# A change to a kernel

A Trainium2 kernel in raw Bass. Each change is traced through the code before it is run; then its result is given, and at the end why.

## The inputs

From the reference program:

~~~python
D_MODEL = 1024
BATCH = 1
SEQ = 256
DEPTH = 2
HEAD_DIM = 64
POOL_WIDTH = D_MODEL // 4
POOL_WINDOWS = (2, 4, 8, 16)
N_POOL_GROUPS = len(POOL_WINDOWS)
POOL_GROUP_DIM = POOL_WIDTH // N_POOL_GROUPS
CONV_WIDTH = (3 * D_MODEL) // 8
CONV_KERNEL = 31
SGU_WIDTH = D_MODEL - POOL_WIDTH - CONV_WIDTH
SGU_HEADS = SGU_WIDTH // HEAD_DIM
CHUNK = 128
D_MIX = POOL_WIDTH + CONV_WIDTH + SGU_WIDTH
D_IN = POOL_WIDTH + 2 * CONV_WIDTH + 2 * SGU_WIDTH
D_FF = ((8 * D_MODEL // 3 + 127) // 128) * 128
N_EXPERTS = 8
TOP_K = 2
D_FF_EXPERT = 7 * D_MODEL // 2
N_MOD = 6
EPS = 1e-6
CTX_LEN = 256
GRID_W = 64
HG_WIDTH = D_MODEL // 2
HG_DIM = 128
HG_HEADS = HG_WIDTH // HG_DIM
CHUNK_2 = 64
DA_WIDTH = D_MODEL // 4
DA_HEADS = 4
DA_V = DA_WIDTH // DA_HEADS
DA_QK = DA_V // 2
DA_QK_WIDTH = DA_HEADS * 2 * DA_QK
Q_BLOCK = 128
ROPE_THETA = 10000.0
ROPE_AXIS_DIM = DA_QK // 2
FT_WIDTH = D_MODEL // 4
FT_GROUPS = 4
MIX_WIDTH = HG_WIDTH + DA_WIDTH + FT_WIDTH
def setup_inputs(seed=0):
    out = dict(first_inputs(seed))
    for name, value in second_inputs(seed + 1).items():
        if name != "x":
            out[name + "_2"] = value
    return out
def setup_inputs(seed=0):
    import zlib
    import numpy as np
    out = dict(_drawn_inputs(seed))
    spreads = {}
    factors = {'conv_b': 5.903,
     'conv_ln_b': 4.011,
     'router_b': 4.011,
     'norm_g_2': 3.037,
     'hg_lb_logits_2': 8.0,
     'hg_onorm_2': 8.0,
     'da_subln_2': 8.0}
    for name, (base, spread) in spreads.items():
        noise = np.random.default_rng([zlib.crc32(name.encode()), seed]).standard_normal(out[name].shape)
        drawn = base * np.exp(spread * noise) if base else spread * noise
        out[name] = __import__('jax').numpy.asarray(drawn.astype(out[name].dtype))
    for name, factor in factors.items():
        out[name] = (out[name] * factor).astype(out[name].dtype)
    return out
~~~

## The kernel

This version passes the check below. Parts that the changes do not touch are left out, as marked.

~~~python
import math
from contextlib import ExitStack
import numpy as np
import concourse.bass as bass
from concourse import mybir
ALU = mybir.AluOpType
ACT = mybir.ActivationFunctionType
F32 = mybir.dt.float32
U8 = mybir.dt.uint8
I32 = mybir.dt.int32
AX_X = mybir.AxisListType.X
P = 128
# ... lines 13 to 29 left out
SLOTS = 4
# ... lines 31 to 38 left out
class Count:
    def __init__(self):
        self.n, self.k, self.per, self.it = {}, {}, {}, None
    def up(self, sem, by=1):
        s = id(sem)
        if self.it is None:
            self.n[s] = self.n.get(s, 0) + by
            return self.n[s]
        assert s in self.per, sem
        self.k[s] = self.k.get(s, 0) + by
        return self.it * self.per[s] + (self.n.get(s, 0) + self.k[s])
    def at(self, sem):
        s = id(sem)
        now = self.n.get(s, 0) + self.k.get(s, 0)
        return now if self.it is None else self.it * self.per[s] + now
    def begin(self, it, *per):
        self.it, self.per, self.k = it, {id(s): n for s, n in per}, {}
    def end(self, passes):
        for s, n in self.per.items():
            assert self.k.get(s, 0) == n, (self.k.get(s, 0), n)
            self.n[s] = self.n.get(s, 0) + n * passes
# ... lines 60 to 67 stand in the diff
def cover_tiles(T):
    return [(0, t) for t in range(4)] if T == 4 else [(b, t) for t in range(2) for b in range(2)]
def cover_turn(T):
# ... lines 71 to 87 left out
for _r in range(ROUNDS):
    for _k in range(KC):
        for _q, (_bh, _, _, _) in enumerate(strips_of(_r)):
            LAST_READ[gu_slot(_bh, _k)] = (_r, _k, _q)
LAST_READ = {at: n for n, at in LAST_READ.items()}
def shape_constants():
# ... lines 94 to 107 left out
    for g, w in enumerate(POOL_WINDOWS):
# ... lines 109 to 137 left out
def program(nc, a, out, stages):
    ctx = ExitStack()
    with ctx:
        def sb(name, shape, dt=F32):
            return ctx.enter_context(nc.sbuf_tensor("sb_" + name, shape, dt))
        def sem(name):
            return ctx.enter_context(nc.semaphore(name))
        ring = [sb(f"weights{j}", [P, KC, 512]) for j in range(SLOTS)]
        x = sb("x", [P, 4, D])
        hT = sb("hT", [P, KC, 512])
        mixT = sb("mixT", [P, KC, 512])
        xn = sb("xn", [P, 2, D])
        gate_bc = sb("gate_bc", [P, 2, D])
        ident = sb("ident", [P, P])
        ones = sb("ones", [P, P])
        later = sb("later", [P, P])
        eye = sb("eye", [P, STRIP])
        mask_words = sb("mask_words", [P, 2 * (LEVELS - STRIP_LEVEL) * STRIP // 4], I32)
        masks = mask_words[:, :].bitcast(U8).rearrange("p (d l t) -> p d l t", d=2, l=LEVELS - STRIP_LEVEL)
        cols = sb("cols", [P, 310])
        conv_cols = sb("conv_cols", [P, 2 * CC, TAPS])
# ... lines 159 to 164 stand in the diff
        gcol = sb("gcol", [P, 2, 2, 2, KC])
        rope = sb("rope", [P, TX, 2, 32])
        st = sb("stats", [P, 64])
        eps = sb("eps", [P, 1])
        free_marks = sb("free_marks", [1, 16])
        arena = sb("arena", [P, 16384])
        def view(off, *shape):
            n = int(np.prod(shape))
            names = "abcd"[:len(shape)]
            v = arena[:, off:off + n]
            if len(shape) > 1:
                v = v.rearrange(f"p ({' '.join(names)}) -> p {' '.join(names)}",
                                **{c: s for c, s in zip(names[1:], shape[1:])})
            return v
# ... lines 179 to 197 left out
        def ff_space(T):
            n = FFC * T * P
            return view(0, FFC, T * P), view(n, 2, T * P)
# ... lines 201 to 206 stand in the diff
        diag_moe = view(15360, KC, P)
        moe_ring = ring + [view(4096 * j, KC, 512) for j in range(3)]
        hT_flat = hT[:, :, :].rearrange("p k t -> p (k t)")
        mix_flat = mixT[:, :, :].rearrange("p k t -> p (k t)")
# ... lines 211 to 223 left out
        ctx_n = part(mix_flat, 0, TX, D)
        gate_rows = gate_bc[:, 0, 0:512]
        pick = part(mix_flat, 2048, TX, CAP)
        pick_w = part(mix_flat, 2240, TX, 2 * P)
        iota = part(mix_flat, 2752, 2 * P)
        pick_wT = part(mix_flat, 3008, 2, TX, P)
        router = part(mix_flat, 3520, KC, E_)
        router_bias = part(mix_flat, 3584, E_)
        rt = part(mix_flat, 3600, 31, TX, E_)
        flag = sb("overflow", [P, 1], I32)
# ... lines 234 to 245 left out
        state = part(mix_flat, 1024, 2, HEADS, P)
        dqk = part(mix_flat, 0, 4, 512)
# ... lines 248 to 260 left out
        wT = part(mix_flat, 0, 2, 4, P)
        od_tok = part(mix_flat, 1024, 4, 256)
        od_square = part(mix_flat, 0, 2, 256)
        rope_tmp = view(10240, 2, 512)
        row_par = sb("row_par", [P, 320])
        onorm, subln = row_par[:, 0:P], row_par[:, P:P + 64]
        lam4 = row_par[:, 192:320]
        psum = ctx.enter_context(nc.psum_tensor("banks", [P, 8, 512], F32))
# ... lines 269 to 274 left out
        cols_ready = sem("cols_ready")
        cond_cleared = sem("cond_cleared")
        cond_ready = sem("cond_ready")
# ... lines 278 to 283 stand in the diff
        gate_ready = sem("gate_ready")
        x_ready = sem("x_ready")
        ss_ready = sem("ss_ready")
# ... lines 287 to 314 left out
        hb_done = sem("hb_done")
# ... lines 316 to 353 left out
        landed2 = [sem(f"second_landed{j}") for j in range(SLOTS)]
        freed2 = [sem(f"second_freed{j}") for j in range(SLOTS)]
        def landed_of(L):
            return landed if L < 2 else landed2
        def freed_of(L):
            return freed if L < 2 else freed2
        def cond_of(L, s):
            return 0 if L < 2 else 1 + s
# ... lines 362 to 367 stand in the diff
            return (144 if M == 2 and g < 2 else 0) + 48 * g
        def ff_banks(u, T):
            if T == 4:
# ... lines 371 to 434 left out
        def start_x(L):
            return sum(2 * T_OUT[m] for m in stages if m < L) + (TX if L >= 2 else 0)
# ... lines 437 to 453 left out
        DOWN = [(n, kb) for n in range(2) for kb in range(3)]
        T_IN = [2, 2, 4, 4]
        T_OUT = [2, 2, 4, 2]
        slot_k1024 = [w.rearrange("p k n -> p (k n)").rearrange("p (k n) -> p k n", n=D)
                      for w in [r[:, :, :] for r in ring] + moe_ring[SLOTS:]]
        slot_k2048 = [r[:, :, :].rearrange("p k n -> p (k n)").rearrange("p (k n) -> p k n", n=2048) for r in ring]
        slot_gu = [w.rearrange("p k (h n) -> p k h n", h=2) for w in slot_k1024]
        @block.sync
        def _(sp):
# ... lines 463 to 469 left out
            def claim(j, it=0, step=0):
                frd = freed_of(L)[j]
                sp.wait_ge(frd, it + (c.at(frd) + step + 1))
            turn = [0, 0]
            def next_slot():
                g = int(L >= 2)
                turn[g] += 1
                return (turn[g] - 1) % SLOTS
            def plain(src):
# ... lines 479 to 481 left out
                for lo, hi in ((0, h), (h, k)):
                    sp.dma_start(ring[j][:, lo:hi, 0:src.shape[2]], src[:, lo:hi, :]).then_inc(landed_of(L)[j], 16)
                c.up(freed_of(L)[j])
# ... lines 485 to 490 stand in the diff
                            .then_inc(landed_of(L)[j], 16)
                    c.up(freed_of(L)[j])
            def ffn(gate, up, down):
                with_gu, with_down = mods_of_ffn(L)
                for b in range(11):
                    j = next_slot()
                    claim(j)
                    sp.dma_start(ring[j][:, :, 0:GU], gate[:, :, b * GU:(b + 1) * GU]).then_inc(landed_of(L)[j], 16)
                    sp.dma_start(ring[j][:, :, GU:512], up[:, :, b * GU:(b + 1) * GU]).then_inc(landed_of(L)[j], 16)
                    c.up(freed_of(L)[j])
                    mods(with_gu[b])
                for s, (n, kb) in enumerate(DOWN):
                    plain(down[:, kb * 8:min(kb * 8 + 8, FFC), n * 512:(n + 1) * 512])
                    mods(with_down[s])
            def moe(batch):
                def expert(e):
                    for s in range(21):
                        j, rank = s % 7, s // 7
                        claim(j, e * 3, rank)
                        if s == SLOTS:
                            sp.wait_ge(x_ready, start_x(1) + TX)
                        if s < 14:
                            u, half = divmod(s, 2)
                            for h, w in enumerate((moe_gate, moe_up)):
                                sp.dma_start(slot_gu[j][:, :, h, :],
                                             w[bass.ds(e, 1), :, 4 * half:4 * half + 4, u * 512:(u + 1) * 512])\
                                    .then_inc(landed_of(L)[j], 16)
                        else:
                            lo = 4 * (s - 14)
                            for h in range(2):
                                sp.dma_start(slot_k1024[j][:, 2 * h:2 * h + 2, :],
                                             moe_down[bass.ds(e, 1), :, lo + 2 * h:lo + 2 * h + 2, :])\
                                    .then_inc(landed_of(L)[j], 16)
# ... lines 524 to 532 left out
                for j in range(7):
                    c.up(freed_of(L)[j], 3 * E_)
                return None if batch else over
            for n, name in enumerate(("c", "c_2", "c_ctx_2")):
# ... lines 537 to 551 left out
            def late_consts():
# ... lines 553 to 555 left out
                for l in range(2):
                    for n, name in enumerate(("sgu_ln_g", "sgu_ln_b")):
# ... lines 558 to 571 left out
            for L in stages:
                if L < 2:
                    M, groups = mods_of_mixer(L)
                    with_in = [(M, 4 * g + r) for g in groups for r in range(4)]
                    for s, (lo, w) in enumerate(C1_COLS):
                        if s == SLOTS:
                            mods(with_in[:1])
                        plain(w_in1[L][:, :, lo:lo + w])
                        if L == 0 and s == SLOTS - 1:
# ... lines 581 to 586 left out
                else:
                    l = L - 2
                    for j, lo in enumerate(C2_COLS[:SLOTS]):
# ... lines 590 to 602 left out
                    for lo in C2_COLS[SLOTS:]:
# ... lines 604 to 626 left out
        def _(pe):
# ... lines 628 to 633 left out
            def pay(bank):
                while owed:
                    tag(pe.matmul(psum[0:1, bank, 510:512], ones[:, 0:1], ones[:, 0:2], start=True, stop=True))
            def transpose(dst, src, n=P):
                return pe.transpose(dst, src, ident[0:n, 0:n])
            turns = [0, 0]
            def take(L):
                g = int(L >= 2)
                j = turns[g] % SLOTS
# ... lines 643 to 648 stand in the diff
                    for q in range(4):
                        k = 2 * r + kk
                        mm = pe.matmul(psum[32 * q:32 * q + 32, bank, :], cond[:, k, :],
                                       slot_k2048[j][:, kk, q * 512:(q + 1) * 512], start=(k == 0), stop=(k == KC - 1))
                        if (kk, q) != (1, 3):
# ... lines 654 to 659 stand in the diff
            def mods_turn(M, g, bank):
                pe.wait_ge(rows_copied, c.up(rows_copied))
                for q in range(4):
                    lo = turned_at(M, g) + 12 * q
                    ins = pe.matmul(psum[:, bank, lo:lo + 12], rows[:, q * P:(q + 1) * P], strip_sel[:, :],
# ... lines 665 to 677 left out
            def turn_tile(t, bank, src=None):
                pe.wait_ge(xn_ready, c.up(xn_ready))
                for k in range(KC):
                    tr = transpose(psum[:, bank + k // 4, (k % 4) * P:(k % 4 + 1) * P],
                                   (xn[:, t % 2, :] if src is None else src)[:, k * P:(k + 1) * P])
# ... lines 683 to 688 left out
            def project_T(L, chunks, T, place, sem):
# ... lines 690 to 697 left out
                owed.append(freed_of(L)[j])
            def project(L, j, w, tiles, place, sem):
# ... lines 700 to 706 left out
                owed.append(freed_of(L)[j])
            def mixer1(L):
# ... lines 709 to 711 left out
                M, groups = mods_of_mixer(L)
# ... lines 713 to 745 left out
                mods_turn(M, groups[0], 3)
# ... lines 747 to 767 left out
            def out_proj1(L):
# ... lines 769 to 787 left out
                M, groups = mods_of_mixer(L)
                if len(groups) > 1:
                    mods_turn(M, groups[1], 3)
# ... lines 791 to 797 left out
                owed.append(freed_of(L)[w[0]])
# ... lines 799 to 819 left out
            def mixer2(L):
# ... lines 821 to 899 left out
                for d in range(2):
# ... lines 901 to 909 left out
                    owed.append(freed_of(L)[j])
# ... lines 911 to 914 left out
                owed.append(freed_of(L)[j])
# ... lines 916 to 925 left out
                owed.append(freed_of(L)[j])
# ... lines 927 to 930 left out
                owed.append(freed_of(L)[j])
# ... lines 932 to 943 left out
                def turn_gates(n):
                    for d, t in enumerate(SCAN[n]):
# ... lines 946 to 952 left out
                def near(d, dst, k, q):
                    for h in range(HEADS):
                        for b in range(4):
                            at = slice(h * P + STRIP * b, h * P + STRIP * (b + 1))
# ... lines 957 to 991 left out
                def outputs(n, d):
# ... lines 993 to 1000 left out
                    for h in range(HEADS):
                        at = slice(h * P, (h + 1) * P)
# ... lines 1003 to 1009 left out
                for n, step in enumerate(SCAN):
# ... lines 1011 to 1043 left out
            def ffn(L, T):
                ffT, _ = ff_space(T)
                with_gu, with_down = mods_of_ffn(L)
# ... lines 1047 to 1054 stand in the diff
                        mods_turn(*waiting.pop(0), 7)
                _, hb_tok = cover_space(T)
                hidden = c.at(hb_done)
                js = [take(L) for _ in range(cover_loads(T))]
                for n, (b, t) in enumerate(cover_tiles(T)):
# ... lines 1060 to 1069 left out
                    if t == T - 1:
                        owed.append(freed_of(L)[js[b]])
                for loads in with_gu[:len(js)]:
                    ride(loads)
                first_u = 2 * len(js)
                for b in range(len(js), 11):
                    j = take(L)
                    for cc in range(2):
                        u = 2 * b + cc
                        n = u - first_u
                        if n < 2:
                            pe.wait_ge(hb_done, hidden + (2 * n + 2 if T == 4 else n + 1))
                        else:
                            pe.wait_ge(hb_done, hidden + 4 + n - 1)
                        for half, dst in enumerate(ff_banks(u, T)):
# ... lines 1085 to 1093 left out
                        if n == 0:
                            pe.wait_ge(hb_done, hidden + 4)
                            for at, (first, t) in enumerate(cover_tiles(T)):
                                for h in range(2):
                                    lo = (2 * first + h) * T * P + t * P
                                    tr = transpose(psum[:, 4 + lo // 512, lo % 512:lo % 512 + P],
# ... lines 1100 to 1105 stand in the diff
                        if s == 0:
                            pe.wait_ge(cover_copied, c.up(cover_copied))
                        else:
# ... lines 1109 to 1111 left out
                c.up(hb_done, 4 + FFC - first_u)
                last_hidden = c.at(hb_done)
                gated = T_OUT[L]
                for s, (n, kb) in enumerate(DOWN):
                    j = take(L)
                    kn = min(8, FFC - 8 * kb)
                    if n == 0 and kb == 2:
                        pe.wait_ge(hb_done, last_hidden)
                    for t in range(T):
                        if n == 0 and kb == 0 and t == 2:
                            pe.wait_ge(hb_done, last_hidden - 1)
                        if T == 4 and n == 1 and kb == 0 and t >= 2:
                            pe.wait_ge(y_gated, gated + t - 1)
                        bank = down_bank(T, n, t)
                        for k in range(kn):
                            mm = pe.matmul(psum[:, bank, :], ffT[:, 8 * kb + k, t * P:(t + 1) * P], ring[j][:, k, :],
# ... lines 1128 to 1135 left out
                            mm.then_inc(down_done, 1)
                        else:
                            tag(mm)
# ... lines 1139 to 1144 stand in the diff
                    turn_tile(1, 4)
                    tile_in()
                    tile_in()
# ... lines 1148 to 1156 left out
            def route_positions():
                pe.wait_ge(selected, c.up(selected))
                sel = [rt[:, SEL, t, :] for t in range(TX)]
                pe.matmul(psum[:, 7, 0:E_], later[:, :], sel[0], start=True, stop=True)
                pe.matmul(psum[:, 7, E_:2 * E_], ones[:, :], sel[0], start=True, stop=False)
                pe.matmul(psum[:, 7, E_:2 * E_], later[:, :], sel[1], start=False, stop=True)
                pe.matmul(psum[:, 7, 2 * E_:3 * E_], ones[:, :], sel[0], start=True, stop=False)
                pe.matmul(psum[:, 7, 2 * E_:3 * E_], ones[:, :], sel[1], start=False, stop=True).then_inc(positions, 1)
# ... lines 1165 to 1176 left out
            def scatter(done=scattered):
                if done is scattered:
# ... lines 1179 to 1182 left out
                for t in range(TX):
                    for ab in range(2):
                        for n in range(2):
                            rows = slice(64 * n, 64 * n + 64)
# ... lines 1187 to 1189 left out
            def moe(batch):
# ... lines 1191 to 1193 left out
                def expert(first=False, last=False):
                    here = set()
                    def arrived(n):
                        if n not in here:
                            here.add(n)
                            pe.wait_ge(landed[n % 7], c.up(landed[n % 7], 32))
                    def gate_up(r):
                        for k in range(KC):
                            for q, (bh, g, lo, w) in enumerate(strips_of(r)):
# ... lines 1203 to 1208 left out
                                if (r, k, q) in LAST_READ:
                                    done = freed[LAST_READ[r, k, q] % 7]
                                    if (k, q) == (KC - 1, 3):
                                        owed.append(done)
# ... lines 1213 to 1215 left out
                    def turn(r):
# ... lines 1217 to 1224 left out
                    def down(s):
                        j = (14 + s) % 7
                        arrived(14 + s)
                        def part_of(q, bank, k, g, n, start, stop):
                            lo = (GROUPS * (k // 2) + g) * GROUP
                            return pe.matmul(psum[32 * q:32 * q + 32, bank, :], ex_ff[:, k % 2, lo:lo + GROUP],
# ... lines 1231 to 1239 left out
                        else:
                            mm.then_inc(ex_y_done, 1)
                            owed.append(freed[j])
                    for r in range(ROUNDS):
# ... lines 1244 to 1247 left out
                        if r:
                            turn(r - 1)
# ... lines 1250 to 1253 left out
                    for s in range(7):
                        down(s)
                        if s == 0:
                            turn(ROUNDS - 1)
                        if s == 3 and not last:
# ... lines 1259 to 1262 left out
                    if not last:
# ... lines 1264 to 1281 left out
            for n, (height, lo) in enumerate(PACKS):
# ... lines 1283 to 1329 left out
        def _(act):
# ... lines 1331 to 1335 left out
            def copy_rows(bank):
                act.wait_ge(rows_ready, c.up(rows_ready))
                act.activation(rows[:, :], psum[:, bank, :], ACT.Copy).then_inc(rows_copied, 1)
# ... lines 1339 to 1388 left out
            def mixer1(L):
# ... lines 1390 to 1405 left out
                copy_rows(7)
# ... lines 1407 to 1419 left out
                if len(groups) > 1:
                    copy_rows(6)
# ... lines 1422 to 1432 left out
            def mixer2(L):
# ... lines 1434 to 1457 left out
                for n, (b, t) in enumerate(FIRST_TILES[L]):
# ... lines 1459 to 1509 left out
                for n, step in enumerate(SCAN):
# ... lines 1511 to 1514 left out
                    for d in range(2):
                        if step[d] < W:
                            act.wait_ge(level_put[d], c.up(level_put[d], LEVELS - STRIP_LEVEL))
                            for b in range(4):
                                r = slice(STRIP * b, STRIP * (b + 1))
# ... lines 1520 to 1541 left out
                for s in range(W // 2):
                    copy_gate(s, (6, 2)[s])
                heads_out(4, P, 0)
                out_norm(L)
# ... lines 1546 to 1552 stand in the diff
                    act.wait_ge(gu_done, c.up(gu_done))
                    act.activation(sg_tok[:, n, :], psum[:, n, 0:GU], ACT.Silu).then_inc(silu_done, 1)
                loads = cover_loads(T)
                for b in range(11):
                    for u in (2 * b, 2 * b + 1) if b >= loads else ():
                        act.wait_ge(gu_done, c.up(gu_done))
                        act.activation(sg[:, u % 2, :], ff_banks(u, T)[0], ACT.Silu).then_inc(silu_done, 1)
                    if b == loads:
# ... lines 1561 to 1575 stand in the diff
                        x_root(t, junk_of["down"])
                    act.wait_ge(mods_ready, c.up(mods_ready))
                    for t in range(TX):
# ... lines 1579 to 1590 left out
            def moe(batch):
# ... lines 1592 to 1598 left out
                def expert(last=False):
# ... lines 1600 to 1612 left out
                    if not last:
# ... lines 1614 to 1630 left out
            act.activation(cond[:, :, 0:3], cond_raw[:, :, :].rearrange("p n k -> p k n"), ACT.Silu).then_inc(cond_ready, 1)
# ... lines 1632 to 1635 left out
            copy_rows(0)
# ... lines 1637 to 1665 left out
        def _(dve):
            c = Count()
            TT = dve.tensor_tensor
            TS = dve.tensor_scalar
            STT = dve.scalar_tensor_tensor
# ... lines 1671 to 1674 left out
            def mods_to_columns(M, groups, bank):
                for g in groups:
                    lo = turned_at(M, g)
                    at = lambda ap: ap.rearrange("p (b q) s -> p q b s", q=4)
                    bias = cols[:, 118 + 48 * M + 16 * g:118 + 48 * M + 16 * (g + 1)].rearrange("p (n o) -> p n o", o=1)
                    ins = TT(at(modcol[:, M % 2, 16 * g:16 * (g + 1), :]),
# ... lines 1681 to 1686 stand in the diff
                    ins = STT(acol[:, L % 2, i, s, :], m[:, 8:16], 1.0, gain_cols(L, i), ALU.add, ALU.mult)
                return ins
            def gate_columns(L, i):
# ... lines 1690 to 1714 left out
            def norm(t, dst=None):
                inverse(RS + t)
                TS(xn[:, t % 2, :] if dst is None else dst, x[:, t, :], st[:, RS + t:RS + t + 1], None, ALU.mult)\
                    .then_inc(xn_ready, 1)
            def norm_copy(L, i, t, bank):
                dve.wait_ge(xn_turned, c.up(xn_turned))
                s = t // TX if L >= 2 else 0
                for k in range(KC // 2):
                    ins = TS(hT[:, k, t * P:(t + 1) * P], psum[:, bank, k * P:(k + 1) * P],
                             acol[:, L % 2, i, s, k:k + 1], shift_col(L, i, k, s), ALU.mult, ALU.add)
                ins.then_inc(hT_dve, 1)
            def gated_add(done, t, n, bank):
                dve.wait_ge(done, c.up(done))
                at = slice(n * 512, (n + 1) * 512)
                link(TT(prod, psum[:, bank, :], gate_bc[:, 0, at], ALU.mult))
                ins = TT(x[:, t, at], x[:, t, at], prod, ALU.add)
# ... lines 1731 to 1735 left out
            def gate_half(done, t, n, bank):
                dve.wait_ge(y_squared, c.up(y_squared))
                at = slice(n * 512, (n + 1) * 512)
                ins = TT(ybuf[:, t, at], psum[:, bank, :], gate_bc[:, t // TX, at], ALU.mult)
# ... lines 1740 to 1743 left out
            def normed_add(t):
                inverse(YR + t)
                STT(x[:, t, :], ybuf[:, t, :], st[:, YR + t:YR + t + 1], x[:, t, :], ALU.mult, ALU.add).then_inc(x_ready, 1)
# ... lines 1747 to 1758 left out
            def mixer1(L):
# ... lines 1760 to 1766 left out
                def taps(some):
                    for k in some:
                        for ch in range(CC):
                            g = glu[:, ch, k:k + SEQ]
                            w = conv_cols[:, L * CC + ch, k:k + 1]
                            if k == 0:
                                ins = TS(conv_y[:, ch, :], g, w, cols[:, 100 + 3 * L + ch:101 + 3 * L + ch], ALU.mult, ALU.add)
                            else:
                                dve.wait_ge(dve_link, c.at(dve_link) - (CC - 1))
                                ins = STT(conv_y[:, ch, :], g, w, conv_y[:, ch, :], ALU.mult, ALU.add)
# ... lines 1777 to 1791 left out
                for t in range(TX):
                    v = psum[:, 4 + t, 0:SGU_W]
                    link(TS(v_n[:, t, :], v, st[:, AGG + 2 * t:AGG + 2 * t + 1], st[:, VR + t:VR + t + 1],
                            ALU.subtract, ALU.mult))
                    link(TT(v_n[:, t, :], v_n[:, t, :], sgu_ln[:, 2 * L, :], ALU.mult))
                    ins = TT(v_n[:, t, :], v_n[:, t, :], sgu_ln[:, 2 * L + 1, :], ALU.add)
# ... lines 1798 to 1801 left out
                for n in range(TX * CC):
                    t, j = n // CC, n % CC
                    for h in range(2):
                        r = slice(64 * h, 64 * h + 64)
# ... lines 1806 to 1811 left out
                link(TS(lnw[:, 0, :], psum[:, 7, 0:SEQ], 1.0 / CONV_W, None, ALU.mult))
# ... lines 1813 to 1816 left out
                M, groups = mods_of_mixer(L)
                dve.wait_ge(mods_turned, c.up(mods_turned))
                mods_to_columns(M, groups[:1], 3)
# ... lines 1820 to 1830 left out
            def mixer2(L):
# ... lines 1832 to 1870 left out
                def forget(d, t):
# ... lines 1872 to 1874 left out
                    TS(f, f, -1.0, 1.0, ALU.mult, ALU.add).then_inc(forget_ready, 1)
                def attention_max(u):
# ... lines 1877 to 1880 left out
                    TS(st[:, NMX:NMX + 2], st[:, MX:MX + 2], -ATT_SCALE, None, ALU.mult).then_inc(attn_max, 1)
                def attention_weights(u):
# ... lines 1883 to 1886 left out
                    link(TS(weights[:, u % 2, 0:N], probs[:, 0, 0:N], st[:, RDEN:RDEN + 1], None, ALU.mult))
                    STT(weights[:, u % 2, 0:N], probs[:, 1, 0:N], st[:, RDEN + 1:RDEN + 2], weights[:, u % 2, 0:N],
                        ALU.mult, ALU.add).then_inc(attn_w, 1)
# ... lines 1890 to 1903 left out
                def head_norm(tok, width, gain, times):
                    n = HEADS * width
                    four = lambda ap: ap.rearrange("p (h n) -> p h n", h=HEADS)
                    for t in range(W):
                        tmp = (o_square if times is not None else od_square)[:, t % 2, 0:n]
# ... lines 1909 to 1913 left out
                    for t in range(W):
# ... lines 1915 to 1918 left out
                        if times is not None:
# ... lines 1920 to 1935 left out
                def start_pair(n):
                    for d, t in enumerate(SCAN[n]):
# ... lines 1938 to 1982 left out
                def update_state(n, d):
                    dve.wait_ge(state_ps[d], c.up(state_ps[d]))
                    for h in range(HEADS):
                        new = turn_bank(d)[:, h * P:(h + 1) * P]
                        if n:
                            ins = STT(state[:, d, h, :], state[:, d, h, :], whole(n, d)[:, h:h + 1], new, ALU.mult, ALU.add)
# ... lines 1989 to 1991 left out
                def add_outputs(n, d):
# ... lines 1993 to 1996 left out
                    else:
                        ins = TT(o_tok[:, t, :], o_tok[:, t, :], o_bank(d), ALU.add)
                    ins.then_inc(o_added[d], 1)
                for n, step in enumerate(SCAN):
# ... lines 2001 to 2019 left out
            def ffn(L, T):
                ffT, sg = ff_space(T)
                sg_tok, hb_tok = cover_space(T)
                for n in range(4):
                    if n == cover_turn(T):
                        norm_copy(L, 1, T - 1, 4)
                    dve.wait_ge(silu_done, c.up(silu_done))
                    TT(hb_tok[:, n, :], sg_tok[:, n, :], psum[:, n, GU:2 * GU], ALU.mult).then_inc(hb_done, 1)
# ... lines 2028 to 2033 stand in the diff
                for M in sorted({M for M, _ in groups}):
                    mods_to_columns(M, [g for m, g in groups if m == M], 7)
                if groups:
# ... lines 2037 to 2052 left out
            def route():
# ... lines 2054 to 2059 left out
                link(TT(R(LOGIT), psum[:, 0, 0:TX * E_].rearrange("p (t e) -> p t e", t=TX), bias, ALU.add))
                for t in range(TX):
                    link(dve.max(rt[:, TOP, t, :], rt[:, LOGIT, t, :]))
                for t in range(TX):
                    first, second = rt[:, TOP, t, 0:1], rt[:, TOP, t, 1:2]
                    link(TS(rt[:, EQ1, t, :], rt[:, LOGIT, t, :], first, None, ALU.is_equal))
                    link(cumulate(t, EQ1))
                    link(STT(rt[:, SEL1, t, :], rt[:, CUM, t, :], 1.0, rt[:, EQ1, t, :], ALU.is_equal, ALU.mult))
                    link(STT(rt[:, EQ2, t, :], rt[:, LOGIT, t, :], second, rt[:, SEL1, t, :], ALU.is_equal, ALU.subtract))
                    link(TS(rt[:, EQ2, t, :], rt[:, EQ2, t, :], 0.0, None, ALU.max))
                    link(cumulate(t, EQ2))
                    link(STT(rt[:, SEL2, t, :], rt[:, CUM, t, :], 1.0, rt[:, EQ2, t, :], ALU.is_equal, ALU.mult))
                TT(R(SEL), R(SEL1), R(SEL2), ALU.add).then_inc(selected, 1)
# ... lines 2073 to 2075 left out
                link(TS(R0(W1), R0(EXPD), 1.0, None, ALU.add))
                link(dve.reciprocal(R0(W1), R0(W1)))
                link(TT(R0(W2), R0(W1), R0(EXPD), ALU.mult))
                for t in range(TX):
                    link(TS(rt[:, COMB, t, :], rt[:, SEL1, t, :], rt[:, W1, t, 0:1], None, ALU.mult))
                    link(STT(rt[:, COMB, t, :], rt[:, SEL2, t, :], rt[:, W2, t, 0:1], rt[:, COMB, t, :], ALU.mult, ALU.add))
                dve.wait_ge(positions, c.up(positions))
                link(STT(R(POS), psum[:, 7, 0:2 * E_].rearrange("p (t e) -> p t e", t=TX), 1.0, R(SEL), ALU.add, ALU.mult))
                link(TS(R(POS), R(POS), -1.0, None, ALU.add))
                link(dve.reduce_max(rt[:, W1, 0, 1:2], psum[:, 7, 2 * E_:3 * E_], AX_X))
                TS(flag[:, :], rt[:, W1, 0, 1:2], float(CAP), None, ALU.is_gt).then_inc(routed, 1)
                dve.wait_ge(routed, 1)
            def cumulate(t, n):
                return dve.tensor_tensor_scan(rt[:, CUM, t, :], ones[:, 0:E_], rt[:, n, t, :], 0.0, ALU.mult, ALU.add)
            def moe(batch):
                per_token = rt.rearrange("p n t e -> p (n t e)")
                def choose(e):
# ... lines 2093 to 2098 left out
                    for t in range(TX):
                        TS(pick[:, t, :], iota[:, 64:64 + CAP], st[:, PC_ + t:PC_ + t + 1], None, ALU.is_equal)
                    for t in range(TX):
                        ins = TS(pick_w[:, t, :], iota, st[:, PC_ + t:PC_ + t + 1], st[:, CC_ + t:CC_ + t + 1],
                                 ALU.is_equal, ALU.mult)
                    ins.then_inc(picked, 1)
                def lower_half():
                    dve.wait_ge(gathered, c.up(gathered))
                    for k in range(KC // 2):
                        ins = TS(ex_hT[:, k, :], psum[:, 6, k * CAP:(k + 1) * CAP], acol[:, 1, 1, 0, k:k + 1],
                                 shift_col(1, 1, k, 0), ALU.mult, ALU.add)
                    ins.then_inc(ex_dve, 1)
                if batch:
                    link(TS(rt[:, POS, :, :], rt[:, POS, :, :], -float(CAP), None, ALU.add), moe_link)
                choose(0)
                lower_half()
                def expert(e, first=False, last=False):
                    for r in range(ROUNDS):
# ... lines 2117 to 2127 left out
                        if r == 5 and not last:
                            choose(e + 1)
                    if not last:
# ... lines 2131 to 2152 left out
            def add_scattered(t, done=scattered):
                dve.wait_ge(done, c.up(done))
                lo = (6, 2)[t]
                return TT(x[:, t, :], x[:, t, :], psum[:, lo:lo + 2, :].rearrange("p b n -> p (b n)"), ALU.add)
# ... lines 2157 to 2167 left out
            for L in stages:
# ... lines 2169 to 2174 left out
                if L == 1:
# ... lines 2176 to 2187 left out
                    for t in range(TX):
                        inverse(RS + t)
                        STT(x[:, t, :], x[:, t, :], st[:, RS + t:RS + t + 1], final_gain, ALU.mult, ALU.mult)\
# ... lines 2191 to 2203 left out
        @block.gpsimd
        def _(pool):
            pool.memset(cond[:, :, :], 0.0).then_inc(cond_cleared, 1)
# ... lines 2207 to 2212 stand in the diff
                if L == 1:
                    pool.wait_ge(x_ready, start_x(1) + TX)
                    pool.dma_start(router, a["router_w"][0].rearrange("(k p) e -> p k e", p=P)).then_inc(router_in, 16)
# ... lines 2216 to 2238 left out
~~~

## The check

Each version is built for the chip and then run in the instruction-level simulator with its race detector on. The run must end, and the outputs must be finite and agree with the reference within bounds. A version can fail by a data race, a semaphore race, a deadlock, NaN or inf, wrong values, a read of memory that it has not written, or a refusal by the build. The simulator fills memory that was never written with NaN and refuses most reads of bytes that still belong to an earlier tile. The race detector takes semaphore waits and drains, with what follows from them, as order. Queue order serves between TensorE's matmuls and transposes, except in the row-tile case below; on another engine it does not order a compute instruction's write after an earlier compute instruction's read, whatever the distance. It also counts as data races, when nothing orders them, two engines on one PSUM bank and 32-partition quadrant, reads included; two matmuls from different row tiles of one tiling mode into one bank and quadrant; and two Pool instructions in which different Q7 cores both read or both write the same 16 partitions, the cores being counted from each operand's start partition. A wait on an engine's compute instruction covers its earlier compute instructions. Most reads of SBUF or PSUM bytes last written under another tensor's name are refused, padding included.

## Change 1, to the kernel above

~~~diff
--- before.py
+++ after.py
@@ -60,8 +60,13 @@
         self.it, self.per, self.k = None, {}, {}
 MOD_GROUPS = 3
 MIXER_MODS = {0: (0, (1, 2)), 1: (2, (2,))}
-GU_MODS = {0: [[], [(1, 0), (1, 1)]] + [[(1, n)] for n in range(2, 11)], 2: [[(3, n)] for n in range(11)]}
-DOWN_MODS = {0: [[(1, 11)]] + [[(2, n), (2, n + 1)] for n in (0, 2, 4, 6)], 2: [[(3, 11)]]}
+GU_MODS = {0: [[], [(1, 0), (1, 1)]] + [[(1, n)] for n in range(2, 10)] + [[(1, 10), (1, 11)]],
+           2: [[(3, n)] for n in range(11)]}
+DOWN_MODS = {0: [[(2, 4 + n), (2, n)] for n in range(4)], 2: [[(3, 11)]]}
+def on_vector(M, n):
+    return M in (1, 3) or (M == 2 and n < 4)
+def conds_of(M):
+    return (0,) if M < 2 else (1, 2)
 FIRST_TILES = {2: [(0, 2), (0, 3), (1, 2), (0, 0), (0, 1), (1, 3), (1, 0), (1, 1)],
                3: [(b, t) for b in range(2) for t in range(4)]}
 TURNED_IN = {2: {2: 0, 3: 1}, 3: {0: 2, 1: 3}}
@@ -159,6 +164,7 @@
         cond_raw = sb("cond_raw", [P, 3, KC])
         cond = sb("cond", [P, KC, 32])
         strip_sel = sb("strip_sel", [P, 12])
+        sum_sel = sb("sum_sel", [P, 3, 32])
         rows = sb("mod_rows", [P, 512])
         modcol = sb("modcol", [P, 2, MODC, 3])
         acol = sb("acol", [P, 2, 2, 2, KC])
@@ -201,6 +207,8 @@
         def cover_space(T):
             return view(14 * T * P, 4, GU), view(14 * T * P + 4 * GU, 4, GU)
         ybuf = view(12288, 4, D)
+        def mod_sums(L, i):
+            return mix_flat[:, 2048 * i:2048 * (i + 1)] if L == 0 else view(12288 + 2048 * i, 2048)
         diag1 = view(7552, KC, P)
         diag_mix = view(12288, 2, KC, P)
         diag_ffn = view(9216, 2, KC, P)
@@ -278,6 +286,7 @@
         rows_ready = sem("rows_ready")
         rows_copied = sem("rows_copied")
         mods_turned = sem("mods_turned")
+        sums_linked = sem("sums_linked")
         mods_ready = sem("mods_ready")
         diag_ready = sem("diag_ready")
         gate_spread = sem("gate_spread")
@@ -362,6 +371,9 @@
         def mods_of_ffn(L):
             gu, down = GU_MODS.get(L, []), DOWN_MODS.get(L, [])
             return gu + [[]] * (11 - len(gu)), down + [[]] * (6 - len(down))
+        def mods_of_step(L, i):
+            return sum(mods_of_ffn(L), [])[i]
+        mod_at, summed_at = {}, {}
         def mods_of_mixer(L):
             return MIXER_MODS.get(L, (None, ()))
         def turned_at(M, g):
@@ -485,6 +497,7 @@
             def mods(loads):
                 for M, n in loads:
                     j, (g, r) = next_slot(), divmod(n, 4)
+                    mod_at[M, n] = j, (turn[int(L >= 2)] - 1) // SLOTS + 1
                     claim(j)
                     for kk in range(2):
                         sp.dma_start(slot_k2048[j][:, kk, :], ada[M][:, 2 * r + kk, g * 2048:(g + 1) * 2048])\
@@ -643,6 +656,21 @@
                 turns[g] += 1
                 pe.wait_ge(landed_of(L)[j], c.up(landed_of(L)[j], 32))
                 return j
+            def skip(L):
+                g = int(L >= 2)
+                j = turns[g] % SLOTS
+                turns[g] += 1
+                c.up(landed_of(L)[j], 32)
+            def mods_sum(L, M, g, bank):
+                j, use = mod_at[M, 4 * g + 3]
+                pe.wait_ge(freed_of(L)[j], use + 1)
+                conds = conds_of(M)
+                for i, cn in enumerate(conds):
+                    for q in range(4):
+                        mm = pe.matmul(psum[32 * q:32 * q + 32, bank, :], sum_sel[:, cn, :],
+                                       mod_sums(L, i)[:, q * 512:(q + 1) * 512], start=(i == 0), stop=(i == len(conds) - 1))
+                mm.then_inc(rows_ready, 1)
+                summed_at[M, g] = c.up(rows_ready)
             def mods_load(L, r, bank):
                 j = take(L)
                 for kk in range(2):
@@ -654,6 +682,7 @@
                             tag(mm)
                 if r == 3:
                     mm.then_inc(rows_ready, 1)
+                    c.up(rows_ready)
                 else:
                     tag(mm)
                 owed.append(freed_of(L)[j])
@@ -1047,8 +1076,18 @@
                 waiting = []
                 def ride(loads):
                     for M, n in loads:
+                        if on_vector(M, n):
+                            skip(L)
+                            continue
                         mods_load(L, n % 4, 6)
                         if n % 4 == 3:
+                            waiting.append((M, n // 4))
+                def sum_up(i):
+                    for M, n in mods_of_step(L, i - 1):
+                        if on_vector(M, n) and n % 4 == 3:
+                            if L == 0 and i >= 11:
+                                pe.wait_ge(hb_done, last_hidden)
+                            mods_sum(L, M, n // 4, 0 if L == 0 and i >= 11 else 6)
                             waiting.append((M, n // 4))
                 def turn_waiting():
                     while waiting:
@@ -1100,6 +1139,7 @@
                                                    hb_tok[:, at, h * P:(h + 1) * P])
                             tr.then_inc(cover_turned, 1)
                     owed.append(freed_of(L)[j])
+                    sum_up(b)
                     ride(with_gu[b])
                     s = b - len(js)
                     if s < max(T // 2, 1):
@@ -1139,6 +1179,7 @@
                         if t == 0:
                             turn_waiting()
                     owed.append(freed_of(L)[j])
+                    sum_up(11 + s)
                     ride(with_down[s])
                 if L == 0:
                     turn_tile(0, 2)
@@ -1546,7 +1587,13 @@
             def ffn(L, T):
                 ffT, sg = ff_space(T)
                 sg_tok, _ = cover_space(T)
-                with_gu, with_down = mods_of_ffn(L)
+                def copy_groups(i):
+                    for M, n in mods_of_step(L, i - 1) if i else ():
+                        if on_vector(M, n) and n % 4 == 3:
+                            copy_rows(0 if L == 0 and i >= 11 else 6)
+                    for M, n in mods_of_step(L, i):
+                        if not on_vector(M, n) and n % 4 == 3:
+                            copy_rows(6)
                 for n in range(4):
                     if n == cover_turn(T):
                         norm_copy(L, 1, T - 1, 4)
@@ -1561,15 +1608,11 @@
                         act.wait_ge(cover_turned, c.up(cover_turned))
                         act.activation(arena[:, 0:1024], psum[:, 4:6, :].rearrange("p b n -> p (b n)"), ACT.Copy)\
                             .then_inc(cover_copied, 1)
-                    for _, n in with_gu[b]:
-                        if n % 4 == 3:
-                            copy_rows(6)
+                    copy_groups(b)
                     if 0 <= b - loads < max(T // 2, 1):
                         copy_gate(b - loads, 4)
-                for loads in with_down:
-                    for _, n in loads:
-                        if n % 4 == 3:
-                            copy_rows(6)
+                for s in range(len(DOWN)):
+                    copy_groups(11 + s)
                 if L == 0:
                     c.up(down_done, 4)
                     for t in range(TX):
@@ -1681,6 +1724,34 @@
                              psum[:, bank, lo:lo + 48].rearrange("p (q b s) -> p q b s", q=4, b=4),
                              at(bias.to_broadcast((P, 16, 3))), ALU.add)
                 link(ins)
+            last_load = [None]
+            def mods_half(L, M, n, kk):
+                g, r = divmod(n, 4)
+                j, use = mod_at[M, n]
+                if kk == 0:
+                    dve.wait_ge(landed_of(L)[j], 32 * use)
+                    if last_load[0] is not None:
+                        m, last = last_load[0], mod_at[last_load[0]]
+                        dve.wait_ge(freed_of(L)[last[0]], last[1] + 1)
+                        if r == 0:
+                            dve.wait_ge(rows_ready, summed_at[m[0], m[1] // 4])
+                    last_load[0] = M, n
+                conds = conds_of(M)
+                for i, cn in enumerate(conds):
+                    for h in range(2):
+                        at = slice(1024 * h, 1024 * (h + 1))
+                        acc, w, by = mod_sums(L, i)[:, at], slot_k2048[j][:, kk, at], cond[:, 2 * r + kk, cn:cn + 1]
+                        if r == kk == 0:
+                            ins = TS(acc, w, by, None, ALU.mult)
+                        else:
+                            if kk:
+                                dve.wait_ge(sums_linked, c.at(sums_linked) - (2 * len(conds) - 1))
+                            ins = STT(acc, w, by, acc, ALU.mult, ALU.add)
+                        if kk and (i, h) == (len(conds) - 1, 1):
+                            ins.then_inc(freed_of(L)[j], 1)
+                        else:
+                            ins.then_inc(sums_linked, 1)
+                            c.up(sums_linked)
             def scale_columns(L, i):
                 for s in range(1 if L < 2 else 2):
                     m = modcol[:, L % 2, 24 * i:24 * i + 24, cond_of(L, s)]
@@ -2028,6 +2099,14 @@
                 for u in range(2 * cover_loads(T), FFC):
                     dve.wait_ge(silu_done, c.up(silu_done))
                     TT(ffT[:, u, :], sg[:, u % 2, :], ff_banks(u, T)[1], ALU.mult).then_inc(hb_done, 1)
+                    halves = [(M, n, kk) for M, n in mods_of_step(L, u // 2 - 1) if on_vector(M, n) for kk in range(2)]
+                    for M, n, kk in halves[len(halves) // 2:] if u % 2 else halves[:len(halves) // 2]:
+                        mods_half(L, M, n, kk)
+                for i in range(10, 11 + len(DOWN)):
+                    for M, n in mods_of_step(L, i):
+                        if on_vector(M, n):
+                            for kk in range(2):
+                                mods_half(L, M, n, kk)
                 groups = [(M, n // 4) for loads in sum(mods_of_ffn(L), []) for M, n in loads if n % 4 == 3]
                 if groups:
                     dve.wait_ge(mods_turned, c.up(mods_turned, len(groups)))
@@ -2207,6 +2286,10 @@
             pool.memset(eps[:, :], EPS)
             for n, free in enumerate(freed + freed2):
                 pool.memset(free_marks[0:1, n:n + 1], 0.0).then_inc(free, 1)
+            sel = sum_sel[:, :, :].rearrange("p s m -> p (s m)")
+            for cn in range(3):
+                pool.memset(sel[:, 33 * cn:33 * cn + 1], 1.0)
+                pool.memset(sel[:, 33 * cn + 1:min(33 * cn + 33, 96)], 0.0)
             pool.memset(ones[:, :], 1.0).then_inc(ones_set, 1)
             pool.memset(pool_bd, 0.0).then_inc(pool_cleared, 1)
             for L in stages:
~~~

### Trace

1. The diff, hunk by hunk.
- Tables: `GU_MODS`, `DOWN_MODS` rearranged. `on_vector` sends M=1, M=3 and M=2 with n<4 to the Vector engine. `conds_of` added.
- New SBUF `sum_sel` [P,3,32]; `mod_sums` is mixT for L=0, otherwise arena from 12288.
- New semaphore `sums_linked`; dictionaries `mod_at`, `summed_at`; helper `mods_of_step`.
- SP `mods` records (slot, use).
- PE: `skip`, `mods_sum` (bank 6 or 0, `rows_ready`), a count in `mods_load`, `sum_up` calls.
- ACT: `copy_groups` replaces the copies.
- DVE: `mods_half`, called in the ffT loop and after it, with `last_load`.
- Pool: memsets of `sum_sel`.

2. Tables. L=0 steps: 1 has (1,0),(1,1); steps 2 to 9 have (1,2) to (1,9); step 10 has (1,10),(1,11); steps 11 to 14 have (2,4+n),(2,n). Each pair occurs once. PE loads only (2,4) to (2,7) there. L=2 steps 0 to 11 carry (3,0) to (3,11), all on DVE.

3. Is `sum_sel` wholly written? Flat, ones land at 0, 33, 66; zeros at 1..32, 34..65, and 67..95 through `min(33 * cn + 33, 96)`. All 96 columns are covered, and they stand before the memset of `ones` that increments `ones_set`. Where PE waits for `ones_set` is left out; such a wait would cover the earlier Pool memsets.

4. Does the arithmetic agree? PE formerly accumulated `cond[:, k, :]` against `slot_k2048[j][:, kk, ...]` with k=2r+kk. DVE forms the same products per partition, and the matmul against `sum_sel[:, cn, :]` sums partitions into row 32q+cn. For M=1 rows 1 and 2 become zero; `cond_of` reads column 0 for L<2. For M=2,3 the conditions are 1 and 2, and `cond_of` reads 1+s. The values are right. fp32 operands in SBUF, with a [P,1] scalar, are legal for DVE.

5. Is `use` the right count? `next_slot` has already raised `turn`, so `(turn-1)//SLOTS + 1` is the one-based use of slot j within its group. Each use adds 32 to `landed`, so `32 * use` fits. `freed` starts at 1 from Pool's memset and rises once per use, so use u is released at u+1. `mods_sum` waits `use + 1`, which matches. Releases by PE and DVE on one slot are chained by SP's `claim`, so different increments cannot meet the wait early.

6. Links inside `mods_half`, one condition. kk=0 gives two `sums_linked` increments. kk=1, h=0 waits c-1, the first; its own increment then makes h=1 wait for the second. With two conditions the offset is 3 over four increments, also right. The final one increments `freed` instead. For a following load, kk=0 waits `freed` of the previous load, which orders its read of `acc`. At r=0, `rows_ready` orders the overwrite after PE's read.

7. Does L=0 stall over slots? Relative load order: gu0 0, gu1 1, (1,0) 2, (1,1) 3, gu2 4, (1,2) 5, gu3 6, (1,3) 7, gu4 8, up to gu10 20, (1,10) 21, (1,11) 22, d0 23, (2,4) 24, (2,0) 25, d1 26, and (2,3) 34, d4 35, d5 36.
- First trip: gu3 needs slot 2, freed by DVE at u=4 after (1,0); u=4 needs only gu2.
- Middle: `sum_up(4)` waits for (1,3), whose second half DVE does after u=9, and PE has already issued u=9. The owed release of gu4 is not needed for that.
- Last: `sum_up(15)` waits for (2,3) at 34, which needs (2,6) at 30 freed; that release rides on d3's tags. d4 at 35 needs (2,2) freed by DVE.
No cycle appears in L=0. The summing group (1,2) comes from `sum_up(11)`, before DVE's (2,0) needs its `rows_ready`.

8. ACT order. i=11 copies bank 0 for (1,11); i=14 copies bank 6 for (2,7); i=15 copies bank 0 for (2,3). PE's increments come in the same order: `sum_up(11)`, `ride` at step 14, `sum_up(15)`. The reason for bank 0 is that bank 6 holds the open (2,4..7) accumulation. `down_bank` is left out, so a clash of bank 0 with the down outputs is not judged.

9. What does `last_load` carry between layers? It is made once, `last_load = [None]`, in the DVE function, and only `mods_half` sets it. Nothing in the diff, which prints all of its uses, resets it. After L=0 it holds (2,3). L=1 makes no call, because `mods_of_ffn(1)` is empty. So the first call in L=2 is (3,0), kk=0, with last_load=(2,3).

10. The lines then run as
`m, last = last_load[0], mod_at[last_load[0]]` and
`dve.wait_ge(freed_of(L)[last[0]], last[1] + 1)`.
`mod_at[2,3]` was recorded under L=0, in the count of `freed`. But L is now 2, so `freed_of(L)` is `freed2`, a different set of semaphores with its own count. The question is whether `freed2[j]` could already be that high.

11. Numbers. Within L=0's FFN alone (2,3) is index 34, so use is at least 34//4+1 = 9, and the mixer's loads before it raise it further. The wait is for at least 10. At that moment L=2 is at u=2 (T=4, `cover_tiles` uses only b=0). `freed2[j]` has its Pool increment plus one per released use. Reaching 10 takes nine releases of one slot, about 33 or more loads in L=2 before that point. Mixer 2 loads `C2_COLS` in strips of at most 512 columns; the widths HG 512, DA 256 and FT 256 with a few projections each, plus the output projection, make roughly ten loads. So each slot stands near 3 or 4. The exact list is left out, but 33 loads would mean over 16000 columns.

12. Can it rise later while DVE waits? DVE at u=2 is followed by no further `hb_done` and no release of the (3,n) loads. PE waits at `pe.wait_ge(hb_done, hidden + 4 + n - 1)` a few chunks on, ACT waits for `gu_done`, and SP's `claim` waits for `freed2` of the slots held by M=3 loads. SP can gain a few loads at most before that. DVE waits for ever.

13. Could L=0 and L=2 be in different programs? Groups 0 and 1 of M=2's modulation are loaded in L=0's FFN into on-chip `modcol` and serve L=2, so one program holds both.

14. Remaining places. `mod_sums` for L=2 lies over `ybuf` (12288 on), written in the FFN by `gate_half` after the sums have been consumed; DVE's sums and the PE read are covered by `rows_ready` and `mods_turned`. For L=0, mixT was last read by the output projection, whose results DVE has added before the FFN. Space grows by 384 bytes per partition; the total cannot be formed.

15. Weighing. Values, counts and slot order in L=0 hold on the printed lines; bank 0 stays unproved. The wait at the first M=3 load is compared against the wrong semaphore family and is unreachable on every schedule, so it ranks first. Forecast: the run gets through layers 0 and 1 and then hangs in the FFN of L=2.

Verdict before the run: it deadlocks (chance of passing: 5 in 100).

### Result

The version deadlocked.

~~~text
DeadlockException: Deadlock detected!
simulate(): machine quiescent with 52 timeline(s) still parked — deadlock:
  core 0 I-10842: parked on SemWait { wait: SyncWait { sync_type: semaphore, id: 159, ant_name: Some("hb_done"), wait_mode: sem_ge_imm, wait_value: Some(28), wait_reg: None }, receive_overhead_ns: 29 }
  core 0 I-1260: parked on SemWait { wait: SyncWait { sync_type: semaphore, id: 204, ant_name: Some("second_freed2"), wait_mode: sem_ge_imm, wait_value: Some(4), wait_reg: None }, receive_overhead_ns: 0 }
  core 0 I-14182: parked on SemWait { wait: SyncWait { sync_type: semaphore, id: 157, ant_name: Some("gu_done"), wait_mode: sem_ge_imm, wait_value: Some(30), wait_reg: None }, receive_overhead_ns: 8 }
[cut]
~~~

## Trying a fix

Step 10 found it. `hb_done` 28 is PE at u=5 needing DVE's u=3; `gu_done` 30 is ACT awaiting u=5; `second_freed2` 4 is SP's claim, likely behind (3,0). DVE's own wait lies in the cut. Forgetting `last_load` per FFN suffices: the sums change place.

~~~diff
--- before.py
+++ after.py
@@ -2092,4 +2092,5 @@
                 ffT, sg = ff_space(T)
                 sg_tok, hb_tok = cover_space(T)
+                last_load[0] = None
                 for n in range(4):
                     if n == cover_turn(T):
~~~

The first half of (3,0) now waits only for `landed2`, and later loads wait for `freed2` counts recorded in the same layer. No count or space changes. The dropped `rows_ready` wait guarded mixT, while L=2 sums in the arena from 12288. Earlier readers there are likely ordered through `x_ready` and the norm. The remaining risk is a race or bank clash in left-out lines that the deadlock hid. Chance of passing: 84 in 100.

The patched version passed the check.

The pass confirms that nothing parks and that the check finds no hidden race or bank clash; the patched version was not run on a chip. The patch cures the fault. It gives up only the two waits from layer 0 to layer 2, which nothing needs, since the sums move from mixT to the arena; the change stays whole. The arena's earlier readers were a guess at left-out lines, marked "likely". The other "likely" can be settled: PE parks at u=5, inside gu2, so gu2 has landed and SP's next claim is for (3,2), four loads after (3,0) and so on its slot. The printed lines show no other place to mend.

## Why change 1 failed

A semaphore value means something only with its own semaphore. The rule comes from the code: `freed_of(L)` gives `freed` below layer 2 and `freed2` from there on, each with its own count, so a use number recorded under one cannot be awaited on the other. `mod_at` and `last_load`, which carry a load's use number from one layer to the next, are new with the change: before it PE accumulated the loads in PSUM and released the slots through `owed`. A chip would likely hang too (not run): the Trainium skill's page on debugging hangs lists unsatisfiable semaphore waits as a cause.

The trace in hindsight. The forecast was right. Steps 9 to 12 decided it, and they hold. One reason is inexact: step 8 says that bank 0 is used because bank 6 holds the open (2,4..7) accumulation, but on PE the two sums into bank 0, `sum_up(11)` and `sum_up(15)`, come before (2,4) opens it and after (2,7) closes it. Nothing turned on that. Recounted: (2,3) is relative load 34, so use is at least 9; ten on one slot needs nine releases, the ninth use falling at load 33 or later; 33 × 512 is 16896 columns. Step 11's "roughly ten loads" was an estimate over the left-out `C2_COLS`; the parked wait for 4 on `second_freed2` supports it. Step 3's wait for `ones_set`, step 8's bank 0 and step 14's mixT rested on left-out lines. Those lines stand unchanged in the patched version, which settles them for the simulator only.

To carry over. When a change keeps the last use of a slot in build-time state across layers that switch semaphore families, check that the later wait names the semaphore under which the count was recorded.
